# A change to a kernel

A Trainium2 kernel in Tile. Each change is traced through the code before it is run; then its result is given, and at the end why.

## The inputs

From the reference program:

~~~python
D_MODEL = 1024
BATCH = 1
SEQ = 1024
DEPTH = 2
CTX_LEN = 256
GRID_W = 64
D_MIX = D_MODEL
D_SSD = D_MIX // 2
SSD_HEAD_DIM = 64
SSD_HEADS = D_SSD // SSD_HEAD_DIM
SSD_GROUPS = 2
SSD_HPG = SSD_HEADS // SSD_GROUPS
SSD_STATE = 128
SSD_CONV = 3
SSD_CHUNK = 128
D_S5 = D_MIX - D_SSD
S5_CH = 16
S5_GROUPS = D_S5 // S5_CH
S5_STATE = 64
FFN_CONV = 3
D_FF = 2816
XBC_DIM = D_SSD + 2 * SSD_GROUPS * SSD_STATE
D_PROJ = D_SSD + XBC_DIM + 2 * SSD_HEADS + D_S5
NORM_EPS = 1e-6
kernel_name = 'hybrid_bidir_ssd_s5_flow_block'
~~~

The reference program's inputs, by name, type and shape:

~~~text
x: float32 [1, 1024, 1024]
c: float32 [1, 1024]
ctx: float32 [1, 256, 1024]
c_ctx: float32 [1024]
w_ada: float32 [2, 1024, 6144]
b_ada: float32 [2, 6144]
g_pre_mix: float32 [2, 1024]
g_post_mix: float32 [2, 1024]
g_pre_ffn: float32 [2, 1024]
g_post_ffn: float32 [2, 1024]
w_in: float32 [2, 1024, 2064]
ssd_conv_w: float32 [2, 3, 1024]
ssd_conv_b: float32 [2, 1024]
ssd_dt_bias: float32 [2, 2, 8]
ssd_a_log: float32 [2, 2, 8]
ssd_d: float32 [2, 8]
ssd_norm_g: float32 [2, 512]
s5_a_re: float32 [2, 2, 32, 64]
s5_a_im: float32 [2, 2, 32, 64]
s5_log_dt: float32 [2, 2, 32]
s5_b_re: float32 [2, 32, 64, 16]
s5_b_im: float32 [2, 32, 64, 16]
s5_c_re: float32 [2, 32, 16, 64]
s5_c_im: float32 [2, 32, 16, 64]
s5_d: float32 [2, 512]
s5_glu_w: float32 [2, 512, 512]
s5_glu_b: float32 [2, 512]
w_out: float32 [2, 1024, 1024]
ffn_w_up: float32 [2, 1024, 5632]
ffn_conv_w: float32 [2, 3, 5632]
ffn_conv_b: float32 [2, 5632]
ffn_w_down: float32 [2, 2816, 1024]
~~~

## The kernel

This version passes the check below. Parts that the changes do not touch are left out, as marked.

~~~python
import itertools
import math
from contextlib import ExitStack
import concourse.bass as bass
import concourse.tile as tile
from concourse import mybir
from concourse._compat import with_exitstack
F32 = mybir.dt.float32
F32R = mybir.dt.float32r
I32 = mybir.dt.int32
AF = mybir.ActivationFunctionType
OP = mybir.AluOpType
AX = mybir.AxisListType
P = 128
D = 1024
KT = D // P
# ... lines 17 to 19 left out
DEPTH = 2
NCH = TOK // P
NG = 32
GP = 16
# ... lines 24 to 38 left out
        self.kern, self.eng, self.last = kern, eng, None
# ... lines 40 to 61 left out
class Steps:
    def __init__(self, todo):
        self.todo, self.out, self.gen = list(todo), None, None
    def begin(self):
        self.out, self.gen = [], iter(())
        if self.todo:
            self.gen = self.todo.pop(0)(self.out)
            next(self.gen)
    def step(self):
        next(self.gen, None)
# ... lines 72 to 74 left out
        for _ in self.gen:
# ... lines 76 to 79 left out
class Steps:
    def __init__(self, todo):
        self.todo, self.out, self.gen = list(todo), None, None
    def begin(self):
        self.out, self.gen = [], iter(())
        if self.todo:
            self.gen = self.todo.pop(0)(self.out)
            next(self.gen)
    def step(self):
        next(self.gen, None)
# ... lines 90 to 92 left out
        for _ in self.gen:
# ... lines 94 to 97 left out
class Kern:
    def __init__(self, ctx, tc, I, out):
        self.ctx, self.tc, self.nc, self.I, self.out = ctx, tc, tc.nc, I, out
# ... lines 101 to 105 left out
    def pools(self):
        tc, ctx = self.tc, self.ctx
        self.const = ctx.enter_context(tc.tile_pool(name="const", bufs=1))
        self.par = ctx.enter_context(tc.tile_pool(name="par", bufs=2))
        self.tiny = ctx.enter_context(tc.tile_pool(name="tiny", bufs=1))
        self.wp = ctx.enter_context(tc.tile_pool(name="wp", bufs=2))
# ... lines 112 to 116 left out
    def pool(self, name, bufs=1, **kw):
        return self.tc.tile_pool(name=name, bufs=bufs, reuse_waits="tile", **kw)
    def tick(self, n=1):
        for _ in range(n):
# ... lines 121 to 140 left out
    def order(self, later, first):
        self.tc.add_manual_dep(later.ins, first.ins.name,
# ... lines 143 to 169 left out
    def vexp(self, out, x, shape, pool=None):
# ... lines 171 to 186 left out
        s1, s2 = mk("ve_s1", I32), mk("ve_s2", I32)
# ... lines 188 to 190 left out
        v.tensor_scalar(s1, h, 127.0, 8388608.0, op0=OP.add, op1=OP.mult)
        v.tensor_scalar(s2, k, 127.0, 8388608.0, op0=OP.add, op1=OP.mult)
        v.scalar_tensor_tensor(q, q, 1.0, s1.bitcast(F32), op0=OP.add, op1=OP.mult)
        v.tensor_tensor(out, q, s2.bitcast(F32), op=OP.mult)
# ... lines 195 to 232 left out
    def s5_tables(self, l, pool, pa):
        nc, I = self.nc, self.I
# ... lines 235 to 240 left out
        if True:
            if True:
# ... lines 243 to 253 left out
                step = pa.tile([32, 2], F32, name="step")
# ... lines 255 to 291 left out
                t1 = pa.tile([P, 4, 32], F32, name="t1")
# ... lines 293 to 313 left out
                sq = pa.tile([P, 2, 32], F32, name="sq")
# ... lines 315 to 329 left out
    def s5_tabw(self, l, T, par, pool, engs, G=2, nb=2, lag=0):
        nc = self.nc
        pw, nC, bb, dcol = par
        def put(w, e, d):
            for i in range(0, G, 2):
                ps = self.psum()
                for g in range(2):
                    for j in range(2):
                        self.pe.transpose(ps[:, (2 * g + j) * P:(2 * g + j + 1) * P],
                                          w[j][:, i + g].rearrange("p k c -> p (k c)"), self.ident)
                ws = pool.tile([P, 2, 2 * P], F32, name="ws", bufs=3 if lag else 1)
                nc.scalar.copy(ws.rearrange("p g n -> p (g n)"), ps)
                g0 = G * e + i
                self.defer(1, lambda ws=ws, g0=g0: self.sp.dma_start(
                    T["wt"][:, g0:g0 + 2, d].rearrange("p g j n -> p g (j n)"), ws))
# ... lines 345 to 355 left out
    def s5_tabc(self, l, T, par, pool, engs, G=2, nb=2, lag=0):
# ... lines 357 to 372 left out
        def put(cc, bd, q, d, e):
            if e == 0:
                st["pk"] = self.psum()
            pk = st["pk"]
            k0 = 1 if d else 0
            for g in range(G):
                i = G * e + g
                for j in range(2):
                    self.pe.matmul(pk[32 * i:32 * i + 32, :P], bd[:, d, j, i].rearrange("p a c -> p (a c)"),
                                   cc[j][:, g, k0:k0 + 8].rearrange("p k c -> p (k c)"),
                                   start=j == 0, stop=j == 1, tile_position=(0, 32 * i))
            if e < 4 // G - 1:
                return
            pkv = pk[:, :P].rearrange("p (k c) -> p k c", c=CH)
            if d == 0:
                kks = st["kks"] = pool.tile([P, 15, CH], F32, name="kks")
                v.tensor_copy(kks[:, 7:15], pkv)
                v.scalar_tensor_tensor(kks[:, 7], self.eye16, dcol[:, q:q + 1], kks[:, 7], op0=OP.mult, op1=OP.add)
            else:
                kks = st["kks"]
                v.tensor_copy(kks[:, 0:7], pkv[:, 0:7])
                v.tensor_tensor(kks[:, 7], pkv[:, 7], kks[:, 7], op=OP.add)
                self.defer(1, lambda: self.sp.dma_start(dap(kk, q * P * 240, [[240, P], [1, 240]]),
                                                        kks.rearrange("p k c -> p (k c)")))
# ... lines 397 to 414 left out
        for _ in range(4 + 4 * lag):
# ... lines 416 to 461 left out
    def s5_scan(self, T, X, pool):
# ... lines 463 to 470 left out
        for s in range(CA // 2 - GAP // 2):
# ... lines 472 to 482 left out
            t1 = pool.tile([P, 2, 2, GP], F32, name="sc1", bufs=2)
            t2 = pool.tile([P, 2, 2, GP], F32, name="sc2", bufs=2)
# ... lines 485 to 498 left out
    def s5_out(self, T, ut, xh, yd, pool, c0=0):
# ... lines 500 to 502 left out
        for q in range(GP + 2):
            if q < GP:
                C = self.unit(4 * P).rearrange("p (g d m) -> p g d m", g=2, d=2)
# ... lines 506 to 519 left out
            if q % 4 == 0:
                Y = pool.tile([P, 8, CA], F32, name="Y8")
# ... lines 522 to 528 left out
            self.free(C_, H_, *((K_, U_) if q % 2 else ()))
            r = 2 * (q % 4)
            nc.scalar.copy(Y[:, r:r + 2, c0:], pv[:, :, c0:])
# ... lines 532 to 537 left out
    def params(self, l, q):
        nc, I, par = self.nc, self.I, self.par
        v = nc.vector
        pr = self.prs[l] = {}
# ... lines 542 to 557 left out
        nt = 2 * self.dff // P
        n = 2 * nt
        fc = par.tile([P, 4 * nt], F32, name="fcols")
        fr = [par.tile([P, P], F32, name="frows", tag="rows", bufs=3) for _ in range(2)]
        q.dma_start(fr[0][:n], dap(I["ffn_conv_w"], l * 3 * nt * P, [[P, n], [1, P]]))
        q.dma_start(fr[1][:nt], dap(I["ffn_conv_w"], (l * 3 + 2) * nt * P, [[P, nt], [1, P]]))
        q.dma_start(fr[1][nt:n], dap(I["ffn_conv_b"], l * nt * P, [[P, nt], [1, P]]))
# ... lines 565 to 569 left out
        for i in range(2):
# ... lines 571 to 573 left out
            v.tensor_copy(fc[:, i * n:(i + 1) * n], ps[:, :n])
        pr["ffn"] = [fc[:, i * nt:(i + 1) * nt] for i in range(4)]
# ... lines 576 to 593 left out
    def ada(self, l, pr, blocks, n1, ahead, gap=0):
# ... lines 595 to 598 left out
        nb = len(blocks)
        todo = [(i, k) for i in range(nb) for k in range(0, KT, n1)]
        raws, ps = {}, None
        for n in range(len(todo) + ahead):
            if n < len(todo):
                i, k = todo[n]
                if n1 == 1:
                    raw = self.unit(512).unsqueeze(1)
# ... lines 607 to 609 left out
                self.sp.dma_start(raw, dap(w, (l * D + k * P) * 6 * D + blocks[i] * 512,
                                           [[6 * D, P], [P * 6 * D, n1], [1, 512]]))
            if n >= ahead:
# ... lines 613 to 616 left out
                for kk in range(n1):
                    k = k0 + kk
                    j = k % 4
                    self.pe.matmul(ps[32 * j:32 * j + 32], self.cv[:, k, 30 - 2 * i:62 - 2 * i], raw[:, kk],
                                   start=i == 0 and k < 4, stop=i == nb - 1 and k >= 4, tile_position=(0, 32 * j))
                self.free(raw)
# ... lines 623 to 625 left out
        nc.scalar.copy(sb, ps)
        yield
        ps = self.psum()
        m = 2 * nb
        for j in range(4):
            self.pe.matmul(ps[:, m * j:m * j + m], sb[:, j * P:(j + 1) * P], self.sel[:, :m], start=True, stop=True)
        b4 = lambda t: t.rearrange("p (b j) r -> p b j r", j=4)[:, blocks[0]:blocks[-1] + 1:blocks.step]
        v.tensor_tensor(b4(pr["ada"]), ps[:, :4 * m].rearrange("p (j i r) -> p i j r", j=4, r=2),
                        b4(pr["b_ada"].unsqueeze(2)).to_broadcast([P, nb, 4, 2]), op=OP.add)
    def modvec(self, pr, which, k0=0, k1=KT):
# ... lines 636 to 646 left out
        else:
            s0, gn = (16, "g_post_mix") if which == "G1" else (40, "g_post_ffn")
            t = pr[which] = par.tile([P, 8, 2], F32, name=which)
            v.tensor_tensor(t, a[:, s0:s0 + 8], g(gn), op=OP.mult)
    def split(self, src, nk, n=P, eng=None):
        nc = self.nc
        raw = self.wp.tile([P, KT * P], F32, name="raw")
        hi = self.wp.tile([P, KT * P], F32R, name="whi")
        lo = self.wp.tile([P, KT * P], F32R, name="wlo")
        m = nk * n
        self.sp.last = nc.sync.dma_start(raw[:, :m].rearrange("p (k n) -> p k n", n=n), src)
        nc.scalar.copy(hi[:, :m], raw[:, :m])
        (eng or nc.vector).tensor_tensor(lo[:, :m], raw[:, :m], hi[:, :m].bitcast(F32), op=OP.subtract)
        f = lambda t: t[:, :m].rearrange("p (k n) -> p k n", n=n)
        return f(hi), f(lo)
    def mm3(self, ps, w, a, sl, first=True, last=True):
        mm = self.nc.tensor.matmul
        whi, wlo = w
        for k, (ahi, alo) in enumerate(a):
            mm(ps, whi[:, k], ahi[:, sl], start=first and k == 0, stop=False)
            mm(ps, whi[:, k], alo[:, sl], start=False, stop=False)
            i = mm(ps, wlo[:, k], ahi[:, sl], start=False, stop=last and k == len(a) - 1)
        self.pe.last = i
    def unit(self, n, dt=F32):
        i = self.units.pop(0)
        u = self.act.tile([P, UN], F32, name="unit", tag=f"unit{i}")[:, :n]
        self.unit_of[u.tensor.name] = i
        return u if dt is F32 else u.bitcast(dt)
    def free(self, *ts):
        for t in ts:
            u = self.unit_of.pop(t.tensor.name, None)
            if u is not None:
                self.units.append(u)
    def stats(self, xs, n, pool, bufs=3):
        nc, v = self.nc, self.nc.vector
        tmp = lambda name: pool.tile([P, n], F32, name=name, tag="nt", bufs=bufs)
        acc = tmp("sq")
        for k, x in enumerate(xs):
            self.sqsum(acc, x, k == 0, tmp)
# ... lines 686 to 698 stand in the diff
        for j in range(nt):
            self.pe.matmul(ps[:, j:j + 1], acc[:, j * P:(j + 1) * P], self.ones[:, 0:1], start=True, stop=True)
        rs = self.tiny.tile([P, 5], F32, name="rs")
        self.rstd(rs[:, :nt], ps[:, :nt], nt, cnt)
        yield
        for j0 in range(0, nt, 4):
            m = min(4, nt - j0)
            ps = self.psum()
            for j in range(m):
                self.pe.matmul(ps[:, j * P:(j + 1) * P], rs[:, j0 + j:j0 + j + 1].to_broadcast([P, P]), self.ident,
                                 start=True, stop=True)
            self.nc.scalar.copy(acc[:, j0 * P:(j0 + m) * P], ps[:, :m * P])
    def segs(self, t0, n):
        c = max(0, min(CTX - t0, n))
        return [(slice(a, b), r) for a, b, r in ((0, c, 1), (c, n, 0)) if a < b]
    def prenorm(self, xs, blk, R, A, B, out, pool, eng=None):
        for k in range(KT):
            out.append(self.split_act(self.normed(xs, k, blk, R, A, B, pool), blk[1], eng))
            yield
    def normed(self, xs, k, blk, R, A, B, pool):
        t = pool.tile([P, blk[1]], F32, name="pn_t", tag="nt")
        self.affine(t, xs[k], k, blk, R, A, B)
        self.free(xs[k])
        return t
    def affine(self, t, x, k, blk, R, A, B):
        t0, n, _ = blk
        self.nc.vector.tensor_tensor(t, x, R, op=OP.mult)
        for sl, r in self.segs(t0, n):
            self.nc.scalar.activation(t[:, sl], t[:, sl], AF.Identity, bias=B[:, k, r:r + 1], scale=A[:, k, r:r + 1])
    def halves(self, src, n, out, pool):
        h = n // 2
        v, g = self.nc.vector, self.nc.gpsimd
        lo, hi = slice(0, h), slice(h, n)
        out += [[] for _ in range(7)]
        for k in range(KT // 2):
            b1, b2 = src(k), src(k + 4)
            t12, t34 = self.unit(n), self.unit(n)
            t1, t2, t3, t4 = t12[:, lo], t12[:, hi], t34[:, lo], t34[:, hi]
            g.tensor_tensor(t1, b1[:, hi], b1[:, lo], op=OP.subtract)
# ... lines 738 to 748 stand in the diff
        i, self.ring = self.ring, (self.ring + 1) % 7
        w = pool.tile([P, 2, 4 * P], F32R, name="ws", bufs=5) if i < 5 else \
            self.wp.tile([P, 2, 4 * P], F32R, name="ws", tag="wlo")
        return w[:, 0], w[:, 1]
    def split_to(self, w, x, eng):
        f = lambda t: t[:, :x.shape[1] * P].rearrange("p (k n) -> p k n", n=P)
        hi, lo = f(w[0]), f(w[1])
        self.nc.scalar.copy(hi, x)
        eng.tensor_tensor(lo, x, hi.bitcast(F32), op=OP.subtract)
        return hi, lo
    def left(self, src, out, pool):
        nc, v, g = self.nc, self.nc.vector, self.nc.gpsimd
        m = 4 * P
        raw = {}
        for i in (2, 3, 0, 1):
            raw[i] = pool.tile([P, m], F32, name="rw", bufs=6)
            self.sp.last = nc.sync.dma_start(raw[i].rearrange("p (k n) -> p k n", n=P),
                                             src(i // 2)[:, i % 2 * 4:i % 2 * 4 + 4])
        a11, a12, a21, a22 = [raw[i] for i in range(4)]
        s1, s2, s3, s4 = [self.unit(m) for _ in range(4)]
        put = lambda x, eng: out.append(self.split_to(self.slot(pool), x.rearrange("p (k n) -> p k n", n=P), eng))
        yield
        g.tensor_tensor(s1, a21, a22, op=OP.add)
        put(a11, v)
        yield
        g.tensor_tensor(s2, s1, a11, op=OP.subtract)
        put(s2, v)
        yield
        g.tensor_tensor(s3, a11, a21, op=OP.subtract)
        put(s3, v)
        yield
        put(a22, g)
        yield
        put(s1, v)
        yield
        g.tensor_tensor(s4, a12, s2, op=OP.subtract)
        put(a12, g)
        yield
        put(s4, g)
        self.free(s1, s2, s3, s4)
    def seven(self, w, b, n, ra, rb):
        v = self.nc.vector
        lo, hi = slice(0, n // 2), slice(n // 2, n)
        def mul(i):
            ps = self.psm.tile([P, 512], F32, name="mm")[:, :n // 2]
            self.mm3(ps, w[i], b[i], slice(0, n // 2))
            return ps
        add = lambda o, ps, x: v.tensor_tensor(o, ps, x, op=OP.add)
        self.nc.scalar.copy(ra[:, lo], mul(0))
        yield
        add(ra[:, hi], mul(1), ra[:, lo])
        yield
        add(rb[:, hi], mul(2), ra[:, hi])
        yield
        add(rb[:, lo], mul(3), rb[:, hi])
        yield
        ps = mul(4)
        add(rb[:, hi], ps, rb[:, hi])
        add(ra[:, hi], ps, ra[:, hi])
        yield
        add(ra[:, lo], mul(5), ra[:, lo])
        yield
        add(ra[:, hi], mul(6), ra[:, hi])
        yield
    def split_act(self, t, n, eng=None, new=None):
        hi, lo = new or (self.unit(n, F32R), self.unit(n, F32R))
        self.nc.scalar.copy(hi, t)
        (eng or self.nc.vector).tensor_tensor(lo, t, hi.bitcast(F32), op=OP.subtract)
        return hi, lo
    def residual(self, blk, new):
        t0, n, _ = blk
        out = []
        for k in range(KT):
# ... lines 822 to 828 stand in the diff
        for k in range(KT):
            if res:
                xk = res[k]
            else:
                xk = pool.tile([P, n], F32, name="xk", tag="nt")
                self.sp.dma_start(xk, self.xd[:, k, t0:t0 + n])
            v.tensor_tensor(xs[k], xs[k], R, op=OP.mult)
            for sl, r in self.segs(t0, n):
                v.scalar_tensor_tensor(xs[k][:, sl], xs[k][:, sl], G[:, k, r:r + 1], xk[:, sl], op0=OP.mult, op1=OP.add)
# ... lines 838 to 843 stand in the diff
        xt = pool.tile([P, KT, HB], F32, name="xt", tag="big", bufs=2)
        T = []
        for j in range(n // P):
            tok = t0 + j * P
            for h in range(2):
                t = self.unit(512)
                src = dap(self.I["ctx"], tok * D + 512 * h, [[D, P], [1, 512]]) if tok < CTX else \
                    dap(self.I["x"], (tok - CTX) * D + 512 * h, [[D, P], [1, 512]])
                self.sp.dma_start(t, src)
                T.append(t)
        yield
        for i, t in enumerate(T):
            j, h = i // 2, i % 2
            ps = self.psum()
            for k in range(4):
                self.pe.transpose(ps[:, k * P:(k + 1) * P], t[:, k * P:(k + 1) * P], self.ident)
            self.free(t)
            copy(xt[:, 4 * h:4 * h + 4, j * P:(j + 1) * P], ps.rearrange("p (k t) -> p k t", k=4))
# ... lines 862 to 864 left out
    def save_block(self, xs, blk):
        t0, n, _ = blk
        for k in range(KT):
            self.sp.dma_start(self.xd[:, k, t0:t0 + n], xs[k])
    def store_out(self, xs, blk, pool):
        nc = self.nc
        t0, n, _ = blk
        for j in range(n // P):
            for h in range(2):
                ps = self.psum()
                for k in range(4):
                    self.pe.transpose(ps[:, k * P:(k + 1) * P], xs[4 * h + k][:, j * P:(j + 1) * P], self.ident)
                ob = pool.tile([P, 512], F32, name="ob", tag="nt")
                nc.scalar.copy(ob, ps)
                self.sp.dma_start(dap(self.out, (t0 - CTX + j * P) * D + h * 512, [[D, P], [1, 512]]), ob)
            yield
    def win(self, l, c0, n=P):
        return dap(self.I["w_in"], l * D * 2064 + c0, [[2064, P], [P * 2064, KT], [1, n]])
# ... lines 883 to 900 left out
    def proj_u(self, w, H, m, blocks, ut, pool):
# ... lines 902 to 904 left out
        for parts in blocks:
            for _, t0, n, ps in self.proj(w, H, parts):
                c = t0 // T8 + (GAP if t0 >= CTX else 0)
                nc.scalar.copy(ub[:, :, c:c + n // T8], ps.rearrange("p (c t) -> p t c", t=T8))
            yield
        def put():
            for g in range(8):
                self.sp.dma_start(dap(ut, (8 * m + g) * CA, [[NG * CA, CH], [CH * NG * CA, T8], [1, CA]]),
                                  ub[g * CH:(g + 1) * CH])
        self.defer(0, put)
    def split_dt(self, l):
        nc, g = self.nc, self.nc.gpsimd
        raw = self.wp.tile([P, KT, 16], F32, name="rawdt", tag="raw")
        self.sp.last = nc.sync.dma_start(raw, self.win(l, 1536, 16))
# ... lines 919 to 922 left out
        for d in range(2):
            s = slice(32 * d, 32 * d + 8)
            nc.scalar.copy(dhi[:, :, s], raw[:, :, 8 * d:8 * d + 8])
            g.tensor_tensor(dlo[:, :, s], raw[:, :, 8 * d:8 * d + 8], dhi[:, :, s].bitcast(F32), op=OP.subtract)
        return dhi, dlo
    def proj_dt(self, w, H, parts, dtT):
        for _, t0, n, ps in self.proj(w, H, parts):
            h = t0 // HB
            self.nc.scalar.copy(dtT[64 * h:64 * h + 64, t0 - h * HB:t0 - h * HB + n], ps[:64])
    def proj_z(self, l, H, m, w, parts, xbc, pool, tanh=False):
        nc = self.nc
        for _, t0, n, ps in self.proj(w, H, parts):
# ... lines 935 to 964 left out
    def proj_conv(self, W, H, i, parts, xbc, pr, halo, pool, pp, src=None):
# ... lines 966 to 968 left out
        for b in range(2):
# ... lines 970 to 981 left out
            for _, t0, n, ps in src or self.proj(w, H, part):
                p0 = t0 - HB + 2 if b else (1 if t0 < CTX else o + 1 + t0 - CTX)
                nc.scalar.copy(cv[:, p0:p0 + n], ps)
# ... lines 985 to 992 left out
    def ssd_pre(self, dtT, pr, cumr, keep, pool, S):
# ... lines 994 to 996 left out
        for j0, m in ((0, 3), (3, 2)):
# ... lines 998 to 1000 left out
            for h in range(2):
                pvs.append((5 * h + j0, m, ps[:, :m * P].rearrange("p (c k) -> p c k", k=P)[:, :, 64 * h:64 * h + 40]))
        self.free(dtT)
# ... lines 1004 to 1023 left out
        self.after = v.scalar_tensor_tensor(v3(dA), v3(dt), -1.0, pr["ea"][:, None, :].to_broadcast([P, NCH, 16]),
                               op0=OP.mult, op1=OP.mult)
# ... lines 1026 to 1081 left out
                xt = XT[t] = pool.tile([P, 768], F32, name="xs", bufs=3)
# ... lines 1083 to 1116 left out
    def ssd_loads(self, c, dr, xbc, out, pool):
        nc = self.nc
        C = dict(c=c)
        C["xt"] = pool.tile([P, 768], F32, name="xso", bufs=3)
        self.sp.dma_start(C["xt"], dr["xt"][c])
        if out:
            C["R"] = []
            for d in range(2):
                R = pool.tile([P, 8, P], F32, name="R", bufs=5)
# ... lines 1126 to 1131 left out
    def ssd_first(self, C, hf, S, xbc, dr, pool):
# ... lines 1133 to 1148 left out
        for d, hp in ((0, C["hf"]), (1, C["hb"])):
            R = C["R"][d]
# ... lines 1151 to 1162 left out
        M, E = C["R"]
# ... lines 1164 to 1167 left out
    def ssd_second(self, C, pr, yp, pool):
        nc, v = self.nc, self.nc.vector
        M, xs, bc = C["R"][0], C["xt"], C["bc"]
# ... lines 1171 to 1176 left out
        Y = pool.tile([P, 4, P], F32, name="Y", tag="yt", bufs=self.ytb)
# ... lines 1178 to 1187 left out
    def ssd_norm(self, yp, tok, xbc, Y, blks, pr, pool):
# ... lines 1189 to 1193 left out
        R = yield from self.stats([yp[:, k] for k in range(4)], 2 * P, pool, 2)
        for b, (t0, n, _) in enumerate(blks):
# ... lines 1196 to 1213 left out
    def s5_gate(self, W, G, GS, segs, pieces, Y, pr):
# ... lines 1215 to 1229 left out
        self.free(*itertools.chain(*GS))
    def wout(self, W, blk, y, new, mt, place=None, done=None):
        nc = self.nc
        a = []
        for k in range(KT):
            a.append(self.split_act(y[k], blk[1], new=place and place(k)))
            self.free(y[k])
        for m in range(KT):
            w = W()
            out = new()
            mt.append(out)
            for o, n in blk[2]:
                ps = self.psm.tile([P, 512], F32, name="mm")[:, :n]
                self.mm3(ps, w, a, slice(o, o + n))
                nc.scalar.copy(out[:, o:o + n], ps)
# ... lines 1245 to 1247 left out
        self.free(*itertools.chain(*a))
    def ffn(self, l, blk, h2, new, pr, pool, ng):
        nc, v = self.nc, self.nc.vector
        t0, n, pieces = blk
        nt = self.dff // P
        F = 2 * self.dff
        f = pr["ffn"]
        gsz = -(-nt // ng)
        groups, j = [], 0
        for i in range(ng):
            e = j + (nt - j) // (ng - i)
            groups.append(list(range(j, e)))
            j = e
        def up_tile(j):
            half = []
            for s in range(2):
                ft = s * nt + j
                w = self.split(dap(self.I["ffn_w_up"], l * D * F + ft * P, [[F, P], [P * F, KT], [1, P]]), KT, eng=nc.gpsimd if s or l else None)
                c = pool.tile([P, n], F32, name="fc", bufs=self.fcb)
# ... lines 1267 to 1278 left out
                half.append(c)
# ... lines 1280 to 1283 left out
            nc.scalar.copy(g[:, 0], half[0])
            v.tensor_tensor(g[:, 1], half[0], g[:, 0].bitcast(F32), op=OP.subtract)
            return g[:, 0], g[:, 1]
        G, acc = {}, []
        for gi, grp in enumerate(groups):
# ... lines 1289 to 1294 left out
            for m in range(KT):
                w = self.split(dap(self.I["ffn_w_down"], (l * self.dff + grp[0] * P) * D + m * P,
                                   [[D, P], [P * D, len(grp)], [1, P]]), len(grp), eng=nc.gpsimd)
                if gi == 0:
                    acc.append(new())
                self.tick()
                for o, c in pieces:
                    ps = self.psm.tile([P, 512], F32, name="mm")[:, :c]
                    self.mm3(ps, w, [G[j] for j in grp], slice(o, o + c))
                    if gi == 0:
                        nc.scalar.copy(acc[m][:, o:o + c], ps)
                    else:
                        v.tensor_tensor(acc[m][:, o:o + c], ps, acc[m][:, o:o + c], op=OP.add)
        self.free(*itertools.chain(*h2))
        return acc
    def ffn_halves(self, l, blk, B, W, new, pr, pool, ng, tail, done=None):
        nc, v = self.nc, self.nc.vector
        t0, n, _ = blk
        nt = self.dff // P
        f = pr["ffn"]
        gsz = -(-nt // ng)
        cuts = [nt * i // ng for i in range(ng + 1)]
        groups = [list(range(*c)) for c in zip(cuts, cuts[1:])]
        post = iter(())
        def gate(j, r, out):
            half = []
            for s in range(2):
                ft = s * nt + j
                c = pool.tile([P, n], F32, name="fc", bufs=2)
                nc.scalar.activation(c, r[s], AF.Identity, bias=f[3][:, ft:ft + 1], scale=f[1][:, ft:ft + 1])
                half.append(c)
            yield
            for s in range(2):
                ft = s * nt + j
# ... lines 1329 to 1339 left out
            nc.scalar.copy(g[:, 0], half[0])
            yield
            v.tensor_tensor(g[:, 1], half[0], g[:, 0].bitcast(F32), op=OP.subtract)
            out += [g[:, 0], g[:, 1]]
        def up(j):
            nonlocal post
            w = W.take()
            r = [pool.tile([P, n], F32, name=f"fr{s}", bufs=2) for s in range(2)]
            for i, _ in enumerate(self.seven(w, B, n, *r)):
                W.step()
# ... lines 1350 to 1356 left out
        G, acc = {}, []
        for gi, grp in enumerate(groups):
# ... lines 1359 to 1361 left out
            if gi + 1 == ng:
                self.free(*itertools.chain(*itertools.chain(*B)))
                for _ in post:
                    pass
            for m in range(KT):
                if gi + 1 == ng:
                    next(tail, None)
                if m % 2 == 0:
                    raw = self.wp.tile([P, KT * P], F32, name="raw")[:, :len(grp) * 2 * P]
                    raw = raw.rearrange("p (k n) -> p k n", n=2 * P)
                    self.sp.last = nc.sync.dma_start(raw, dap(self.I["ffn_w_down"], (l * self.dff + grp[0] * P) * D + m * P,
                                                              [[D, P], [P * D, len(grp)], [1, 2 * P]]))
                    w = self.wp.tile([P, 2, 4 * P], F32R, name="wd", tag="whi")
                    w = w[:, 0], w[:, 1]
                else:
                    w = self.unit(4 * P, F32R), self.unit(4 * P, F32R)
# ... lines 1378 to 1380 left out
                if gi == 0:
                    acc.append(new())
# ... lines 1383 to 1385 left out
                self.free(*wu)
                if gi == 0:
                    nc.scalar.copy(acc[m], ps)
                else:
                    v.tensor_tensor(acc[m], ps, acc[m], op=OP.add)
                if gi + 1 == ng and done:
                    done(m, acc[m])
        for _ in tail:
            pass
        return acc
    def mods(self, l, cbs, which, par=False, gap=0):
        if par:
            yield from self.params(l, self.sp)
        yield from self.ada(l, self.prs[l], cbs, 2, 1, gap)
        for w in which:
            self.modvec(self.prs[l], w)
# ... lines 1402 to 1409 stand in the diff
            yield from self.prenorm(mt, blk, R, A, B, out, pool)
    def stream(self, l, blk, md, R, hd, pool):
        pr = self.prs[l]
        t0, n, _ = blk
        v = self.nc.vector
        tmp = lambda name: pool.tile([P, n], F32, name=name, tag="nt")
        yield from self.rms(R[0], n, D)
        for k in range(KT):
            x, xk = tmp("xs"), tmp("xk")
            self.sp.dma_start(x, md[k])
            self.sp.dma_start(xk, self.xd[:, k, t0:t0 + n])
            yield
            v.tensor_tensor(x, x, R[0], op=OP.mult)
            v.scalar_tensor_tensor(x, x, pr["G1"][:, k, 0:1], xk, op0=OP.mult, op1=OP.add)
            self.sp.dma_start(self.xd[:, k, t0:t0 + n], x)
            yield
            self.sqsum(R[1], x, k == 0, tmp)
        yield from self.rms(R[1], n, D)
        for k in range(KT):
            x = tmp("xs")
# ... lines 1430 to 1434 left out
    def stream_out(self, blk, md, R, G, pool):
        t0, n, _ = blk
        v = self.nc.vector
        tmp = lambda name: pool.tile([P, 4, P], F32, name=name, tag="nt")
        yield from self.rms(R, n, D)
        for j in range(n // P):
            t = slice(j * P, (j + 1) * P)
            for h in range(2):
                ks = slice(4 * h, 4 * h + 4)
                x, xk = tmp("xs"), tmp("xk")
# ... lines 1445 to 1454 left out
                ob = pool.tile([P, 512], F32, name="ob", tag="nt")
                self.nc.scalar.copy(ob, ps)
                self.sp.dma_start(dap(self.out, (t0 - CTX + j * P) * D + h * 512, [[D, P], [1, 512]]), ob)
                yield
    def s5_setup(self, l, side, engs):
        pt = self.stack.enter_context(self.pool(f"tp{l}", side=side))
        with self.pool(f"s5a{l}", side=side) as pa:
            tp = yield from self.s5_tables(l, pt, pa)
        with self.pool(f"tab{l}", side=side) as pb:
            yield from self.s5_tabw(l, self.T[l], tp, pb, engs)
            for _ in range(4):
                yield
            yield from self.s5_tabc(l, self.T[l], tp, pb, engs)
# ... lines 1468 to 1470 left out
    def layer(self, l, H):
        nc, dr = self.nc, self.dram
        pr = self.prs[l]
        last = l == DEPTH - 1
        g = nc.gpsimd
        blks = BLK1 if last else BLK0
# ... lines 1477 to 1483 left out
        pz = [(0, CTX, HB - CTX)] + p1 if last else p0 + p1
# ... lines 1485 to 1488 left out
        tile_ = lambda c: lambda: self.split(self.win(l, c * P), KT, eng=g)
        W = Ahead([tile_(4 + i) for i in range(0 if l else 3, 4)] +
                  [lambda m=m: self.split(self.win(l, 1552 + m * P), KT, eng=g) for m in range(4)] +
                  [lambda: self.split_dt(l)] + [tile_(c) for c in (8, 9, 10, 11, 4, 5, 6, 7, 0, 1, 2, 3)])
        if l == 0:
            W.ready.append(self.w2)
            W.fetch()
        with self.inp0 if l == 0 else ExitStack() as es0:
            pool = self.pin if l == 0 else es0.enter_context(self.pool(f"in{l}", side="right"))
            conv = lambda i, p, pp=None, src=None: self.proj_conv(W, H, i, p, xbc, pr, halo, pool, pp, src)
            for i in range(4):
                conv(i, p0, None, self.first.pop(0) if l == 0 and i < 2 else None)
# ... lines 1501 to 1507 left out
            dtT = self.unit(HB)
        with self.pool(f"u{l}") as pu:
            us = [self.proj_u(W(), H, 0, (p0, p1), ut, pu)] if l else []
            if not l:
                for m in range(2):
                    us.append(self.proj_u(W(m == 0), H, m, (p0, p1), ut, pu))
# ... lines 1514 to 1533 left out
        with self.pool(f"inb{l}", side="right") as pool:
# ... lines 1535 to 1545 left out
            def recur():
                yield from self.s5_scan(T, X, px)
# ... lines 1548 to 1585 left out
        first = 0 if not last else 2
        C = {c: self.ssd_loads(c, ds, xbc, c >= first, pool) for c in range(first + 2)}
        self.fgn = 1
        Y, mt = [[None] * KT for _ in range(2)], []
        glu = lambda m: lambda: self.split(dap(self.I["s5_glu_w"], l * 512 * 512 + m * P,
                                               [[512, P], [P * 512, 4], [1, P]]), 4, eng=g)
        wo = lambda m: lambda: self.split(dap(self.I["w_out"], l * D * D + m * P,
                                              [[D, P], [P * D, KT], [1, P]]), KT, eng=g)
        W.todo += [glu(m) for m in range(4)] * 2 + [wo(m) for m in range(KT)] * 2
        def work():
            w = [W(False), W(False)]
            z = lambda b, m: self.proj_z(l, H, m, w[m - 2], [x for x in pz if x[0] == b], xbc, pool, True)
            for m in (2, 3):
                yield from z(0, m)
            self.free(*itertools.chain(*H[0]))
            z1 = itertools.chain(z(1, 2), z(1, 3))
            segs = [blks[0][2], [(0, blks[1][1])]]
            if last:
                segs[0] = [(0, blks[0][1])]
            tot = blks[0][1]
            G, GS = [[], []], [[], []]
            def late():
                if len(GS[0]) < len(G[0]):
                    g5 = G[0][len(GS[0])]
                    self.gate_gelu(g5)
                    GS[0].append(self.split_act(g5, tot))
            with self.pool(f"so{l}") as p2:
                for i, k in enumerate(self.s5_out(T, ut, xh, yd, p2, CTX // T8 + GAP if last else 0)):
# ... lines 1614 to 1616 left out
                    if k > len(G[0]):
                        G[0].append(self.gate_load(yd, k - 1, blks[0][0], segs[0]))
                    if z1 and next(z1, z1) is z1:
                        z1 = None
                        self.free(*itertools.chain(*H[1]))
# ... lines 1622 to 1625 left out
            for k in range(4):
                G[1].append(self.gate_load(yd, k, blks[1][0], segs[1]))
# ... lines 1628 to 1633 left out
            for k in range(4):
                next(gate)
                GS[1].append(self.split_act(G[1][k], tot))
                yield
            next(gate, None)
            yield from self.s5_gate(W, G[1], GS[1], segs[1], blks[1][2], Y[1], pr)
# ... lines 1640 to 1647 left out
        for t in range(NCH + 2):
            if t + 1 < NCH and t + 1 not in C:
                C[t + 1] = self.ssd_loads(t + 1, ds, xbc, t + 1 >= first, pl)
# ... lines 1651 to 1657 left out
            if first <= c < NCH:
# ... lines 1659 to 1661 left out
                if c % 2:
                    norms.append(self.ssd_norm(yp, (c - 1) * P, xbc, Y, blks, pr, pool))
                    next(norms[-1])
            fill(cur, 1)
            if t == 8:
                bg = itertools.chain(bg, self.wout(W, blks[0], Y[0], lambda: self.unit(blks[0][1]), mt))
# ... lines 1668 to 1680 left out
        self.nb = 3
        pn = es.enter_context(self.pool(f"n{l}", self.nb))
        pm = es.enter_context(self.pool(f"m{l}", 8))
        new = lambda: pm.tile([P, blks[0][1]], F32, name="acc")
        mt1, H2 = [], [[], []]
        fs, place, done = ExitStack(), None, None
        if last:
            pg = fs.enter_context(self.pool(f"f{l}", 2))
            self.ring = 0
            nt, F = self.dff // P, 2 * self.dff
            up = lambda j: lambda out: self.left(lambda s: dap(self.I["ffn_w_up"], l * D * F + (s * nt + j) * P,
                                                               [[F, P], [P * F, KT], [1, P]]), out, pg)
            md = [self.dram.tile([P, KT, blks[1][1]], F32, name=f"md{b}") for b in range(2)]
            hd = [self.dram.tile([P, blks[1][1]], F32, name=f"h{k}") for k in range(KT)]
            R = self.wp.tile([P, 2, 512], F32, name="R", tag="adaw", bufs=1)
            def away(d):
                def done(m, x):
                    self.sqsum(R[:, 0], x, m == 0, lambda name: pn.tile([P, 512], F32, name=name, tag="nt"))
                    self.sp.dma_start(d[:, m], x)
# ... lines 1700 to 1705 stand in the diff
                    g = pg.tile([P, 2, n], F32R, name="g", bufs=4)
# ... lines 1707 to 1720 stand in the diff
        self.stack = fs
        if not last:
            pg = fs.enter_context(self.pool(f"f{l}", 2))
        self.fgn = 1 if last else 2
        self.fg = [self.stream(l, blks[1], [md[0][:, k] for k in range(KT)], (R[:, 0], R[:, 1]), hd, pn) if last else
                   self.chain(l, blks[1], mt1, H2[1], pn)]
        if not last:
            self.bg += [self.flag("A1", self.mods(1, range(4), ("A1",), True)),
                        self.s5_setup(1, "right", itertools.repeat(g))]
        self.fcb = 3
        def load(k):
            t = pn.tile([P, blks[1][1]], F32, name="hk", tag="nt")
            self.sp.dma_start(t, hd[k])
            return t
        H = [[], []]
        def finish(b, acc):
            blk = blks[b]
            yield from self.postnorm(acc, blk, pr["G2"], pn, not last)
            if last:
                yield from self.store_out(acc, blk, pn)
            else:
                R = yield from self.stats(acc, blk[1], pn)
                yield from self.prenorm(acc, blk, R, self.prs[1]["A1"], self.prs[1]["ada"], H[b], pn)
        for b, blk in enumerate(blks):
            if last:
                acc = self.ffn_halves(l, blk, H2[b], LW, new, pr, pg, 8, iter(()) if b else self.halves(load, blk[1], H2[1], pn),
                                      None if b else away(md[1]))
            else:
                acc = self.ffn(l, blk, H2[b], new, pr, pg, 5)
            if not last:
                while "A1" in self.flags:
                    self.tick()
                if b == 0:
                    self.bg.append(self.mods(1, range(4, 12), ("G1", "A2", "G2")))
            if last and b == 0:
                self.fg.append(self.stream_out(blk, md[1], R[:, 0], pr["G2"], pn))
            else:
                self.fg.append(finish(b, acc))
        while self.bg or last and self.fg:
# ... lines 1760 to 1763 left out
    def run(self):
# ... lines 1765 to 1783 left out
        with self.pool("r0", side="right") as pool, self.pool("nr0", 3, side="right") as p2, self.pool("s5a0") as pa:
# ... lines 1785 to 1788 left out
            ld = self.load_block(BLK0[0], pool, nc.scalar.copy)
# ... lines 1790 to 1792 left out
            for i in range(2):
                for _ in range(8):
                    next(ada[0])
                ws.append(self.split(self.win(0, (4 + i) * P), KT, eng=g))
# ... lines 1797 to 1799 left out
            st = self.stats(xt, HB, p2)
# ... lines 1801 to 1811 left out
            R = run(st)
# ... lines 1813 to 1827 left out
            self.first = run(pf)
            xt1 = run(ld1)
            self.w2 = self.split(self.win(0, 6 * P), KT, eng=g)
            st = self.stats(xt1, HB, p2)
# ... lines 1832 to 1834 left out
            R = run(st)
# ... lines 1836 to 1842 left out
        def tabs():
            a = 0, self.T[0], tp, ptab, itertools.cycle((v, v, g)), 4, 4, 2
            yield from self.s5_tabw(*a)
            yield from self.s5_tabc(*a)
        self.fgn = 1
        self.fg = [self.flag("tabs", tabs())]
        self.bg = [self.mods(0, range(4, 12), ("G1", "A2", "G2"), False, 1)]
# ... lines 1850 to 1859 left out
_OUTS = [((1, SEQ, D), "float32")]
def kernel(**inputs):
# ... lines 1862 to 1864 left out
    from concourse import mybir as _mybir
    from concourse.bass_utils import run_bass_kernel_spmd as _run
# ... lines 1867 to 1873 left out
    for i, (shape, dtype) in enumerate(_OUTS):
        dt = _mybir.dt.from_np(_np.dtype(dtype))
        outs.append(nc.dram_tensor(f"out_{i}_dram", shape, dt, kind="ExternalOutput").ap())
# ... lines 1877 to 1880 left out
~~~

## The check

Each version is built for the chip and then run in the instruction-level simulator with its race detector on. The run must end, and the outputs must be finite and agree with the reference within bounds. A version can fail by a data race, a semaphore race, a deadlock, NaN or inf, wrong values, a read of memory that it has not written, or a refusal by the build. The simulator fills memory that was never written with NaN and refuses most reads of bytes that still belong to an earlier tile. Tile gives a tile its slot at its first write; tiles of one tag take their slots in the order in which the code first writes them, while other ready work may be reordered; a deadlock over slots is found when the kernel is built. The race detector takes semaphore waits and drains, with what follows from them, as order. Queue order serves between TensorE's matmuls and transposes, except in the row-tile case below; on another engine it does not order a compute instruction's write after an earlier compute instruction's read, whatever the distance. It also counts as data races, when nothing orders them, two engines on one PSUM bank and 32-partition quadrant, reads included; two matmuls from different row tiles of one tiling mode into one bank and quadrant; and two Pool instructions in which different Q7 cores both read or both write the same 16 partitions, the cores being counted from each operand's start partition. A wait on an engine's compute instruction covers its earlier compute instructions. Most reads of SBUF or PSUM bytes last written under another tensor's name are refused, padding included.

## Change 1, to the kernel above

~~~diff
--- before.py
+++ after.py
@@ -686,13 +686,13 @@
         yield
         yield from self.rms(acc, n, len(xs) * P)
         return acc
-    def sqsum(self, acc, x, first, tmp):
+    def sqsum(self, acc, x, first, tmp, eng=None):
         if first:
             self.nc.scalar.activation(acc, x, AF.Square)
         else:
             sq = tmp("sqk")
             self.nc.scalar.activation(sq, x, AF.Square)
-            self.nc.vector.tensor_tensor(acc, acc, sq, op=OP.add)
+            (eng or self.nc.vector).tensor_tensor(acc, acc, sq, op=OP.add)
     def rms(self, acc, n, cnt):
         nt = n // P
         ps = self.psum()
@@ -738,11 +738,14 @@
             v.tensor_tensor(t3, b2[:, hi], b1[:, hi], op=OP.subtract)
             g.tensor_tensor(t2, b2[:, hi], t1, op=OP.subtract)
             v.tensor_tensor(t4, b2[:, lo], t2, op=OP.subtract)
-            for i, t in enumerate((b1[:, lo], t2, t3, t4, t1, b2[:, lo], b2[:, hi])):
-                u = self.unit(n, F32R)
-                self.nc.scalar.copy(u[:, lo], t)
-                (g if i % 2 else v).tensor_tensor(u[:, hi], t, u[:, lo].bitcast(F32), op=OP.subtract)
-                out[i].append((u[:, lo], u[:, hi]))
+            u = self.unit(n, F32R)
+            self.nc.scalar.copy(u[:, lo], b1[:, lo])
+            g.tensor_tensor(u[:, hi], b1[:, lo], u[:, lo].bitcast(F32), op=OP.subtract)
+            out[0].append((u[:, lo], u[:, hi]))
+            for t, eng, i, j in ((b2, v, 5, 6), (t12, g, 4, 1), (t34, v, 2, 3)):
+                x, y = self.split_act(t, n, eng)
+                out[i].append((x[:, lo], y[:, lo]))
+                out[j].append((x[:, hi], y[:, hi]))
             self.free(t12, t34)
             yield
     def slot(self, pool):
@@ -822,7 +825,7 @@
             out.append(new())
             self.sp.dma_start(out[k], self.xd[:, k, t0:t0 + n])
         return out
-    def postnorm(self, xs, blk, G, pool, save, res=None):
+    def postnorm(self, xs, blk, G, pool, save, res=None, each=None):
         nc, v = self.nc, self.nc.vector
         t0, n, _ = blk
         R = yield from self.stats(xs, n, pool, self.nb)
@@ -838,6 +841,8 @@
             if save:
                 self.sp.dma_start(self.xd[:, k, t0:t0 + n], xs[k])
             self.free(xk)
+            if each:
+                each(k)
             yield
     def load_block(self, blk, pool, copy):
         t0, n, _ = blk
@@ -1402,8 +1407,14 @@
     def chain(self, l, blk, mt, out, pool, res=None):
         pr = self.prs[l]
         A, B = pr["A2"], pr["ada"][:, 24:32]
-        yield from self.postnorm(mt, blk, pr["G1"], pool, True, res)
-        R = yield from self.stats(mt, blk[1], pool, self.nb)
+        tmp = lambda name: pool.tile([P, blk[1]], F32, name=name, tag="nt", bufs=self.nb)
+        R = None
+        def each(k):
+            nonlocal R
+            R = R or tmp("sq")
+            self.sqsum(R, mt[k], k == 0, tmp, self.nc.gpsimd)
+        yield from self.postnorm(mt, blk, pr["G1"], pool, True, res, each)
+        yield from self.rms(R, blk[1], D)
         if l == DEPTH - 1:
             yield from self.halves(lambda k: self.normed(mt, k, blk, R, A, B, pool), blk[1], out, pool)
         else:
@@ -1700,6 +1711,7 @@
                 return done
             done = away(md[0])
             LW = Steps([up(j) for j in range(nt)] * 2)
+            LW.begin()
             def place(k):
                 n = blks[1][1]
                 if k < 4:
@@ -1707,14 +1719,15 @@
                     return g[:, 0], g[:, 1]
                 if k < 6:
                     return [pg.tile([P, n], F32R, name="fa", tag=f"fr{s}", bufs=2) for s in range(2)]
-                if k < 7:
-                    return [pg.tile([P, n], F32R, name="fa", tag="fc", bufs=2) for s in range(2)]
+                return [pg.tile([P, n], F32R, name="fa", tag=t, bufs=b) for t, b in ((("fc", 2),) * 2, (("rw", 6),) * 2)[k - 6]]
         res = self.residual(blks[0], lambda: self.unit(blks[0][1]))
         it = self.wout(W, blks[1], Y[1], new, mt1, place, done)
         ch = self.chain(l, blks[0], mt, H2[0], pn, res)
         for _ in range(7):
             fill(it, 1)
             fill(ch, 3)
+            for _ in range(2 * last):
+                LW.step()
         for i in (it, ch):
             fill(i, 100)
         self.before = es
~~~

### Trace

1. The diff, hunk by hunk.
 - `sqsum` gains `eng`, which selects the engine of the add into `acc`.
 - `halves` replaces seven half-width splits by one half-width split (b1 low) and three full-width `split_act` calls over b2, t12 and t34. It touches units and the lists `out[0..6]`.
 - `postnorm` gains `each`, called after `self.free(xk)`.
 - `chain` replaces the second `stats` by squares summed per k on GpSimd, in a tile of tag "nt", followed by `rms`.
 - `LW.begin()` is called right after `LW` is built (last layer).
 - `place(7)` now returns two tiles of tag "rw", bufs 6, in pool `pg`.
 - The interleave loop runs `LW.step()` 2·last times per trip, seven trips.

2. Does `halves` keep its mapping? The old tuple was 0 b1lo, 1 t2, 2 t3, 3 t4, 4 t1, 5 b2lo, 6 b2hi. The new triples are (b2, 5, 6), (t12, 4, 1) and (t34, 2, 3). `t12[:, lo]` is t1, so it goes to 4, and t2 goes to 1. t3 goes to 2 and t4 to 3. Each list still gets one pair per k. Units per k are 2 + 1 + 3·2 = 9, as before (2 + 7). A unit now appears in two lists, and `self.unit_of.pop(t.tensor.name, None)` makes the second free harmless. All operands are in SBUF, so GpSimd is legal for t12. `self.free(t12, t34)` still follows the last read.

3. Can "nt" (three slots) still serve `chain`? In `postnorm` the norm tile R0 lives through all k, and the new R is held from k = 0.
 - k = 0 in the last layer: `res` supplies xk from units, so R0 and R are live.
 - k = 4: R0, R and one `sqk`, which goes once the add on GpSimd has read it.
 - `done` of `wout` also takes one `sqk` from `pn`; it is short-lived too and takes its turn in the third slot.
 - In layer 0, block 1 has no `res`, so xk is an "nt" tile: R0, R, xk. The `scalar_tensor_tensor` reading xk is emitted before `each(k)`, so `sqk` can follow xk in that slot.
 - In `halves` R, b1 and b2 are live and R0 is finished: three.
 No tile needs a slot whose holder is read only after that tile.

4. Is the data of the new sum right? `each(k)` reads `mt[k]`, which is the `xs[k]` that the residual add has just written, and k = 0 writes R by `activation(acc, x, AF.Square)` before any add. `rms(R, blk[1], D)` has the same count as before, len(xs)·P = 1024. The add is SBUF to SBUF on GpSimd, at the same partitions throughout, and Tile orders it against ScalarE and TensorE.

5. Slots of "rw": `left` writes four raw tiles at its first `next`, inside `LW.begin()`. `place(7)` then takes two, in the first resume of `it`. 4 + 2 = 6 = bufs. `up(1)`'s raws come later, after `wout` has consumed place(7). That tag balances.

6. Units: `left` takes s1..s4 at `LW.begin()`, four units earlier than before, and frees them at its last step. The number of units is set in lines left out, so exhaustion cannot be counted here.

7. What do the early steps of `left` write? After `begin` the generator stands at its first `yield`. Steps are then: 1 put(a11), 2 put(s2), 3 put(s3), 4 put(a22), 5 put(s1), 6 put(a12), 7 put(s4). Each `put` calls `self.slot(pool)`. With `self.ring = 0` the seven indices are 0..6. For i < 5 the tile is "ws" with bufs 5 in `pg`, but for i = 5 and 6 it is
 `self.wp.tile([P, 2, 4 * P], F32R, name="ws", tag="wlo")`.
 `self.wp` has `bufs=2`, so "wlo" has two slots. Steps per trip: trip 1 does 1 and 2, trip 2 does 3 and 4, trip 3 does 5 and 6, trip 4 does 7. The index-5 tile is written in trip 3, the index-6 tile in trip 4. Further steps do nothing (`next(self.gen, None)`).

8. Who else uses "wlo" then? `wout` takes its weights by `w = W()`, whose items are `wo(m)`, that is `self.split(...)`, which makes `lo = self.wp.tile([P, KT * P], F32R, name="wlo")`, default tag "wlo". `it` is `wout` for block 1, with m = 0..7. The lines after its copy (1245 to 1247) are left out; at no fewer than one yield per m, one m at most is emitted per `fill(it, 1)`. The seven-trip interleave and `fill(i, 100)` point to one yield per m. `Ahead` is left out as well; its use (`W.ready`, `W.fetch`) suggests one split in advance.

9. When do the two ring tiles release? They are read by `seven` as w[5] and w[6], in `mul(5)` and `mul(6)` of `up(0)`, inside `ffn_halves`. That is emitted after `fill(it, 100)`, so after all of `wout`.

10. The order of first writes in "wlo", with one split in advance: m0 before trip 1; trip 1 m1; trip 2 m2; trip 3 m3, then ring 5; trip 4 m4, then ring 6; trip 5 m5. Two slots:
 - ring 5 takes the slot of m2 once m2's matmuls are done and keeps it;
 - m4 follows m3 in the other slot; ring 6 follows m4 there and keeps it;
 - m5 needs a slot, and both hold tiles first read out in `ffn_halves`.
 A depth of two would move the stuck item to m6, and with no advance it would be m4; each leaves some of m ≤ 7 without a slot.

11. Could the scheduler run `mul(5)` before the rest of `wout`, since H2[0] comes from block 0's chain? `mul` writes a `psm` tile of tag "mm", the tag that `wout` uses for m5, m6 and m7. These are first written in code order, so `mul(5)`'s tile comes after m7's. m7's first matmul reads "whi" of m7, which also has two slots; with m5 and m6 in them, m7's waits for m5's last matmul. That matmul group includes `mm(ps, wlo[:, k], ahi[:, sl], ...)`, which reads "wlo" of m5. So "wlo" m5 waits for `mul(5)` or `mul(6)`, which wait for m7's PSUM tile, which waits for "whi" m7, which waits for m5's matmuls, which wait for "wlo" m5. That is a closed cycle, independent of timing.

12. Did the earlier order avoid this? Without the steps, `left` first ran in `ffn_halves`, where the down weights use "raw", "whi" and units, and no `split` competes for "wlo". So the cycle comes from the moved steps alone.

13. Weighing. The `halves`, `chain` and "rw" changes trace clean. The early units are an open count that could be refused sooner. The certain finding is that two long-lived tiles fill both "wlo" slots while `wout` still needs that tag. The forecast is a deadlock over slots, found as the kernel is built.

Verdict before the run: it deadlocks (chance of passing: 6 in 100).

### Result

The version deadlocked.

~~~text
DeadlockException: Deadlock detected!
Tile ws_23793 (needed by I-23794, InstTensorCopy from kernel.py::759) is waiting for a slot of tag 'ws' (without tag= or offset=, a tile's tag is its name) of pool 'f1' (bufs=5); all of that tag's slots are held by ws_23311, ws_23315, ws_23374, ws_23377, ws_23435.
Tile raw_23696 (needed by I-23699, InstDMACopy from kernel.py::657) is waiting for a slot of tag 'raw' (without tag= or offset=, a tile's tag is its name) of pool 'wp' (bufs=2); all of that tag's slots are held by raw_23541, raw_23659.
Tile wlo_23543 (needed by I-23546, InstTensorTensor from kernel.py::659) is waiting for a slot of tag 'wlo' (without tag= or offset=, a tile's tag is its name) of pool 'wp' (bufs=2); all of that tag's slots are held by ws_23439, ws_23538.
Tile rw_23934 (needed by I-23935, InstDMACopy from kernel.py::768) is waiting for a slot of tag 'rw' (without tag= or offset=, a tile's tag is its name) of pool 'f1' (bufs=6); all of that tag's slots are held by fa_23217, fa_23218, rw_23766, rw_23768, rw_23770, rw_23932.
If the tiles on a line above must be live at the same time, raise bufs= for their tag or give some of them another tag.
  line 1890, in kernel: with _tile.TileContext(nc) as tc:
~~~

## Trying a fix

Steps 7 to 12 found this fault. Both "wlo" slots of `wp` (bufs=2) are held by ws_23439 and ws_23538, the tiles of ring indices 5 and 6, so wlo_23543 of a `wout` split finds none. Those two puts must follow the whole of `wout`.

~~~diff
--- before.py
+++ after.py
@@ -1724,11 +1724,13 @@
         it = self.wout(W, blks[1], Y[1], new, mt1, place, done)
         ch = self.chain(l, blks[0], mt, H2[0], pn, res)
-        for _ in range(7):
+        for i in range(7):
             fill(it, 1)
             fill(ch, 3)
-            for _ in range(2 * last):
+            if last and i < 5:
                 LW.step()
         for i in (it, ch):
             fill(i, 100)
+            for _ in range(2 * last):
+                LW.step()
         self.before = es
         self.stack = fs
~~~

Five early steps fill exactly the five "ws" slots; indices 5 and 6 are first written after `fill(it, 100)`, when no `wout` split is left to want "wlo", whatever the prefetch depth. The four scratch units stay taken for more trips and return before `ch` is finished, so exhaustion is a small open risk. A second fault behind the deadlock, in the GpSimd sums, the "nt" slots or "rw", is the larger one, though all traced clean. Chance of passing: 82 in 100.

The patched version was refused by the build.

~~~text
IndexError: pop from empty list
  line 1419, in chain: yield from self.halves(lambda k: self.normed(mt, k, blk, R, A, B, pool), blk[1], out, pool)
  line 746, in halves: x, y = self.split_act(t, n, eng)
  line 817, in split_act: hi, lo = new or (self.unit(n, F32R), self.unit(n, F32R))
  line 671, in unit: i = self.units.pop(0)
~~~

### A second try, on top of the first

The slot deadlock no longer shows; the first patch fell short on units. `left` takes s1 to s4 in `LW.begin()` and frees them at its seventh step, now after `fill(it, 100)`. Three resumes per trip bring `ch` past two yields of `stats`, eight of `postnorm` and one of `rms` by step 11, so `halves` starts in trip 4 and likely reaches k = 3 in trip 5. There it wants 7·3 + 2 + 1 + 6 = 30 units, 34 with s1 to s4, and line 671 pops an empty list. Before, step 7 freed the four in trip 4. A repair must keep `halves` out until they return. Earlier puts would refill "wlo", so `ch` has to pause: three trips, nine resumes, end inside `postnorm`, and its rest follows the last two puts.

~~~diff
--- before.py
+++ after.py
@@ -1726,5 +1726,6 @@
         for i in range(7):
             fill(it, 1)
-            fill(ch, 3)
+            if not last or i < 3:
+                fill(ch, 3)
             if last and i < 5:
                 LW.step()
~~~

In the last layer `halves` now runs only after `left` has freed its four units, so its own 30 no longer meet those four, as in the version whose trace got past this point. While `ch` pauses, R0 and R keep two of the three "nt" slots and `done` takes the third in turn. Layer 0 keeps its order. The open risks are the left-out unit count in `ffn_halves` and a race or slot fault not yet reached. Chance of passing: 80 in 100.

The patched version passed the check.

The run confirms that five early puts, the last two after `wout`, and a pause of `ch` after nine resumes close both faults; on a chip the patched version was not run. The patch cures them, and gives up two early puts and the overlap of `halves` with `wout`. "A repair must keep `halves` out" is false: fewer scratch units, s4 in s2 say, could also do. The pause is also longer than that aim needs, as resumes 10 and 11 still take no unit for `halves`. The first try's "must follow the whole of `wout`" is too strict: the index-5 tile alone leaves one "wlo" slot, which the splits can take in turn, and it is the second held tile that closes the cycle. Its "return before `ch` is finished" is false as well: by the printed yields, and at one resume per count of `fill`, `ch` needs sixteen of the 21 resumes that the seven trips give it, and step 7 of `left` came after all of them. That k = 3 was reached is a guess at left-out lines.

## Why change 1 failed

The rule comes from the check: tiles of one tag are first written in code order, so a tile held into a later phase takes its slot from those written after it. Before the change the seven puts came in `ffn_halves`, where no `split` asks for "wlo".

The second fault has another rule. `unit` pops a Python list while the kernel is traced, so only a `free` earlier in the code returns a unit; no wait can supply one.

On a chip. The build stops while the instructions are being ordered, so no program exists and nothing reaches a chip.

The trace in hindsight. The forecast was right, by the right cause; steps 7 to 11 decided it. Ids agree with step 7: `ws_23311` and `ws_23315`, `ws_23374` and `ws_23377`, `ws_23435` and `ws_23439`, then `ws_23538`. Three "raw" ids from `raw_23541` on fit m5, m6 and m7. Step 5 says "after `wout` has consumed place(7)"; in the message `fa_23217` and `fa_23218` still hold "rw" beside `rw_23766`, so that holds for the order of the code and not for the order in which the slots were taken. Step 11 sends the chain through "whi"; the message stops one link sooner, at "raw", and does not list "whi" or "mm". Step 10 says "first read out in `ffn_halves`"; the subtraction in `split_to` already reads the hi half, and the matmuls are the last readers. Steps 8 and 10 rested on the left-out yield and `Ahead`. Step 6's doubt did not bite in change 1, whose tracing reached the scheduler, but it did in the first try, which held the four units longer. The patched version passed, so no further fault in the `halves`, `chain` or "rw" hunks showed under the check; none was run alone.

To carry over. When preparation for a later phase is moved ahead of an earlier one, list each tag its tiles borrow from a shared pool. Count the slots left for the earlier phase's remaining tiles, when the borrowed ones are released only in the later phase. Count the scratch units it holds in the same way, up to the line that frees them.
